# A change to a kernel

A Trainium2 kernel in raw Bass. Each change is traced through the code before it is run; then its result is given, and at the end why.

## The inputs

From the reference program:

~~~python
D_MODEL = 1024
BATCH = 1
SEQ = 256
DEPTH = 2
N_EVEN = (DEPTH + 1) // 2
N_ODD = DEPTH // 2
N_Q_HEADS = 8
N_KV_HEADS = 2
HEAD_DIM = 64
Q_GROUP = N_Q_HEADS // N_KV_HEADS
WINDOW = 128
ATTN_BLOCK = 128
ALIBI_MAX = 8.0
CONV_WIDTH_B = D_MODEL // 2
CONV_GROUPS_B = 8
CONV_K_B = 3
Q_DIM = N_Q_HEADS * HEAD_DIM
KV_DIM = N_KV_HEADS * HEAD_DIM
EVEN_IN = Q_DIM + 2 * KV_DIM + 3 * CONV_WIDTH_B
EVEN_MIX = Q_DIM + CONV_WIDTH_B
EVEN_SPLITS = (Q_DIM, Q_DIM + KV_DIM, Q_DIM + 2 * KV_DIM, Q_DIM + 2 * KV_DIM + CONV_WIDTH_B, Q_DIM + 2 * KV_DIM + 2 * CONV_WIDTH_B)
LRU_WIDTH = D_MODEL
LRU_HEADS = 8
LRU_HEAD_DIM = LRU_WIDTH // LRU_HEADS
CONV_K_C = 4
LRU_C = 8.0
D_FF = (D_MODEL * 7) // 2
N_EXPERTS = 8
TOP_K = 2
MOE_BLOCK = 128
NORM_EPS = 1e-6
NEG_INF = -1e30
ROPE_THETA = 10000.0
Q_BLOCK = 128
BIG = 1e9
NSA_HEADS = 8
NSA_KV_GROUPS = 2
NSA_HEADS_PER_GROUP = NSA_HEADS // NSA_KV_GROUPS
CMP_BLOCK = 32
CMP_STRIDE = 16
CMP_HIDDEN = 256
SLC_BLOCK = 64
SLC_TOPK = 16
def setup_inputs(seed=0):
    out = dict(first_inputs(seed))
    for name, value in second_inputs(seed + 1).items():
        if name != "x":
            out[name + "_2"] = value
    return out
def setup_inputs(seed=0):
    import zlib
    import numpy as np
    out = dict(_drawn_inputs(seed))
    spreads = {}
    factors = {'hy_q_gain': 6.118,
     'hy_k_gain': 2.854,
     'rg_gate_a_b': 50.456,
     'rg_gate_x_b': 28.748,
     'cmp_pos_k_2': 32.298,
     'cmp_pos_v_2': 3.238,
     'diff_lk1_2': 5.555,
     'diff_lk2_2': 8.0,
     'sgu_norm_2': 7.964,
     'b_merge_2': 8.0,
     'hy_sinks': 8.0,
     'diff_subln_2': 2.954}
    for name, (base, spread) in spreads.items():
        noise = np.random.default_rng([zlib.crc32(name.encode()), seed]).standard_normal(out[name].shape)
        drawn = base * np.exp(spread * noise) if base else spread * noise
        out[name] = __import__('jax').numpy.asarray(drawn.astype(out[name].dtype))
    for name, factor in factors.items():
        out[name] = (out[name] * factor).astype(out[name].dtype)
    return out
~~~

## The kernel

This version passes the check below. Parts that the changes do not touch are left out, as marked.

~~~python
import math
from contextlib import ExitStack
import numpy as np
import concourse.bass as bass
from concourse import mybir
F32 = mybir.dt.float32
I32 = mybir.dt.int32
U32 = mybir.dt.uint32
ACT = mybir.ActivationFunctionType
ALU = mybir.AluOpType
AX = mybir.AxisListType
P = 128
D = 1024
KT = D // P
T = 256
TT_ = T // P
# ... lines 17 to 20 left out
SLOTW = 2048
COLS = 256
# ... lines 23 to 25 left out
STEPS_1 = 3584 // COLS
STEPS_2 = 2816 // COLS
# ... lines 28 to 33 left out
FILL = {"blocks": 4, "raw": 2, "gelu": 2, "softmax": 3, "sgu": 2, "end": 1,
        "units": (1, 1, 1, 1, 2, 2, 1, 2, 2, 1, 2, 1, 1)}
HEADS_ORDER = ((10, 11), (0,), (1, 2, 3), (4, 5, 6), (7, 8, 9))
TURN_AT = 9
# ... lines 38 to 45 stand in the diff
TWO_PI = 2.0 * math.pi
RG_ORDER = ["x0", "x1", "x2", "g0", "g1", "x3", "g2", "g3", "y0", "g4", "g5", "y1", "g6", "g7", "y2", "y3"]
def job_starts(layers):
    act = [("gains", 1), ("hy_in", 2), ("params_a", 1), ("params_b", 1), ("hy_heads", 5), ("hy_probs", 6 + 2),
           ("hy_attn", 2),
           ("rg_mix", 4 + 4 + 8)]
# ... lines 52 to 59 stand in the diff
        dve += [(f"norm{4 + 2 * l}", 4), (f"cmp_logits{l}", 2), (f"cmp_pv{l}", 2), (f"sgu{l}", 2),
                (f"pv{l}", 12), (f"branch{l}", 12), (f"norm{5 + 2 * l}", 4)]
    starts = {}
    for jobs in (act, dve):
        n = 0
        for name, count in jobs:
            starts[name] = n
            n += count
            starts[name + "_end"] = n
    return starts
def slot_starts(layers):
    order = [("hy_in", 9), ("hy_out", 4), ("ffn0", 3 * STEPS_1), ("rg_x", 4), ("rg_y", 4), ("rg_out", 4),
             ("moe", MOE_SLOTS * NEXP)]
    for l in range(layers):
        first = FILL["blocks"] // 2
        order += [(f"in{l}", 11), (f"fill_a{l}", first), (f"cmp{l}", 4), (f"fill_b{l}", N_Z + 12 - first),
# ... lines 76 to 82 left out
def fused_two_blocks(nc, ins, out):
    L2 = ins["w_in_2"].shape[0]
    JOB = job_starts(L2)
    SLOT = slot_starts(L2)
    with ExitStack() as ctx:
        def sb(name, shape, dt=F32):
            return ctx.enter_context(nc.sbuf_tensor(name, shape, dt))
        sems = {}
        def sem(name):
            if name not in sems:
                sems[name] = ctx.enter_context(nc.semaphore(name))
            return sems[name]
# ... lines 95 to 98 left out
        PJ = sb("proj", [P, 7680])
        ST = sb("stage", [P, 5120])
        TT = sb("heads_feat", [P, 6144])
# ... lines 102 to 117 left out
        wga = sb("nsa_gate_w", [P, KT, 24])
        GA = sb("nsa_gates", [P, TT_, 24])
        posr = sb("cmp_pos_rows", [32, 2, P])
        posT = sb("cmp_pos_cols", [P, 2, 32])
        cmp_sum = sb("cmp_sum", [P, 64])
        w2k = sb("cmp_w2k", [P, 2, 2, HD])
        w2v = sb("cmp_w2v", [P, 2, HD])
        hid = sb("cmp_hidden", [P, 2, 2, 2 * NCMP])
        hidv = sb("cmp_hidden_rep", [P, 2, 2, 4, 32])
        kcT = sb("cmp_keys", [P, 2 * NCMP])
        VB = sb("cmp_values_diag", [P, 2, 4, HD])
        ps = ctx.enter_context(nc.psum_tensor("ps", [P, 8, 512], F32))
        WS = PJ[:, 0:4096].rearrange("p (b m k n) -> p b m k n", b=2, m=4, k=4)
        RB = [GT[:, 1536 + t * P:1536 + (t + 1) * P] for t in range(TT_)]
        HS = PJ[:, 4096:6144].rearrange("p (m k n) -> p m k n", m=4, k=4)
        PR = (PJ[:, 6144:7680], SG[:, 1024:2560])
# ... lines 134 to 139 stand in the diff
        SUM_BANK = {1: 2, 2: 3, 6: 4, 5: 5, 3: 6, 7: 7}
        FIRST_SUM = TT[:, 0:512]
        SUM_PAIR = [TT[:, 512 + 512 * i:1024 + 512 * i] for i in range(2)]
        GU = SG[:, 2560:3584].rearrange("p (b c) -> p b c", b=2)
        selcur = TT[:, 2720:2720 + TT_ * CAP].rearrange("p (t c) -> p t c", t=TT_)
# ... lines 145 to 151 stand in the diff
        ycur = TT[:, 4096:4096 + D]
        yfeat = TT[:, 5120:5120 + KT * CAP].rearrange("p (d c) -> p d c", d=KT)
# ... lines 154 to 157 left out
        tri = TT[:, 3328:3328 + P]
        ones = TT[:, 3456:3456 + P]
        over_f = small[:, 400:401]
        over_i = sb("overflow_flag", [P, 1], I32)
        BT = PT[:, 1, 0:1024].rearrange("p (i k g n) -> p i k g n", i=2, k=16, g=2)
        BT_PAD = PT[:, 1, 0:1024].rearrange("p (a n) -> p a n", n=16)[:, :, NCMP:16]
        HBS = SC[:, 1, :, :].rearrange("p a b -> p (a b)")[:, 0:4 * CAP].rearrange("p (f c) -> p f c", f=4)
# ... lines 165 to 178 left out
        PJ2 = PJ[:, :].rearrange("p (t c) -> p t c", t=TT_)
        SW = PJ2[:, 0, 0:512].rearrange("p (g s) -> p g s", g=4)
        SWT = PJ2[:, 1, 0:512].rearrange("p (g s) -> p g s", g=4)
        GZ = PJ2[:, :, 1280:2304]
# ... lines 183 to 237 left out
        na = sum(n for _, n in rows_a)
        nb = sum(n for _, n in rows_b)
# ... lines 240 to 248 left out
        HEAD_AT = [4 * g + 2 * (i % 2) + i // 2 for g in range(2) for i in range(4)]
        TWICE = ["norm", "norm"]
        POWER_ORDER = TWICE + ["hy_heads"] + 3 * TWICE + L2 * (TWICE + ["sgu", "diff"] + TWICE) + TWICE
        norm_powers = [i for i, n in enumerate(POWER_ORDER) if n == "norm"]
        probs_full, n = [], 6
        for t in (0, 0, 1, 1):
            n += t + 1
            probs_full.append(n)
        n += 2 + 8
        for l in range(L2):
            n += 1 + 1 + 12 + 1 + 1 + 2 + 1
            halves = sum(FILL[k] for k in ("blocks", "raw", "gelu", "softmax", "sgu")) + FILL["units"][0]
            for u in range(12):
                n += (0, 0, 1, 1)[u % 4] + 1
                probs_full.append(n + (halves + 1) // 2)
                halves += FILL["units"][u + 1]
                n += 4 if u == TURN_AT else 0
            n += 2 + (halves + FILL["end"]) // 2
# ... lines 267 to 279 left out
        def fill_slot(l, c):
            first = FILL["blocks"] // 2
            return SLOT[f"fill_a{l}"] + c if c < first else SLOT[f"fill_b{l}"] + c - first
# ... lines 283 to 296 left out
        def _(sp):
            def load(q, src, shape=None, ecount=None):
                if ecount is not None or q >= SLOTS:
                    sp.wait_ge(sem("slots_used"), q - SLOTS + 1 + (0 if ecount is None else ecount))
# ... lines 301 to 359 left out
            def overflow(wg, wu, wd, steps):
                sp.wait_ge(sem("slots_used"), SLOT["in0"])
# ... lines 362 to 376 left out
            sp.wait_ge(sem("slots_used"), SLOT["ffn0"] + 1)
# ... lines 378 to 420 left out
        def _(pool):
# ... lines 422 to 446 left out
            powers, halves = [0], [0]
# ... lines 448 to 459 left out
                    pool.wait_ge(sem("slots_used"), q + e * MOE_SLOTS - SLOTS + 1)
# ... lines 461 to 501 left out
            def turn(name):
                if name == "norm":
                    t = halves[0] % 2
                    pool.wait_ge(sem("sum_squares"), halves[0] + 1)
# ... lines 506 to 525 left out
        def _(pe):
            n_act, n_dve, n_slot = [0], [0], [0]
            def act_job(emit, slot_job=False):
                n = n_act[0]
                if n >= 2:
                    pe.wait_ge(sem("act_drained"), n - 1)
                emit(ps[:, n % 2, :]).then_inc(sem("slots_used" if slot_job else "act_full"), 1)
                n_act[0] += 1
            def dve_job(emit, slot_job=False):
# ... lines 535 to 537 left out
                emit(ps[:, 2 + n % 2, :]).then_inc(sem("slots_used" if slot_job else "dve_full"), 1)
                n_dve[0] += 1
            def slot():
                q = n_slot[0]
                pe.wait_ge(sem(f"slot_in{q % SLOTS}"), 16 * (q // SLOTS + 1))
                n_slot[0] += 1
                return w_slot(q)
# ... lines 545 to 572 left out
            def h_tok(k, t):
                return hT[:, k, t * P:(t + 1) * P]
            def h_all(k):
                return hT[:, k, :]
# ... lines 577 to 593 left out
            def h_of(i):
                def part(k, t, first):
                    if first and k % 4 == 3:
                        pe.wait_ge(sem("dve_drained"), JOB[f"norm{i}"] + 2 * t + k // 4 + 1)
# ... lines 598 to 612 left out
            def start_stage(i, half, after_ffn=None, turned_yet=False):
# ... lines 614 to 617 left out
                w = [slot().rearrange("p (k n) -> p k n", k=KT)]
                pe.wait_ge(sem("act_drained"), max(n - 1, 0))
                half(h, w[0], banks[0], 0, True)
                norm(i, 1)
                w.append(slot().rearrange("p (k n) -> p k n", k=KT))
                pe.wait_ge(sem("act_drained"), n)
                if after_ffn is not None:
                    pe.wait_ge(sem("last_part_added"), after_ffn)
                half(h, w[1], banks[1], 0, False)
# ... lines 627 to 642 stand in the diff
                    lhs, rhs = (b, a) if by_token else (a, b)
                    for k in range(4):
                        for c in (0, 64):
                            mm = pe.matmul(out_[c:c + 64], lhs[:, k, c:c + 64], rhs[:, k, :],
# ... lines 647 to 653 stand in the diff
                ws = [] if begun is None else begun
                ks = range(KT if begun is None else KT // 2)
                if by_feature:
                    ws = [slot().rearrange("p (k n) -> p k n", k=KT) for c in range(4)]
                    for k in range(KT):
                        for c in range(4):
                            mm = pe.matmul(out_cols(0, c), lhs(k, 0, c == 0), ws[c][:, k, :],
                                           start=(k == 0 and c % 2 == 0), stop=(k == KT - 1), skip_group_check=True)
                    mm.then_inc(sem("y_first_full"), 1)
                for t in range(1 if by_feature else 0, TT_):
                    for c in range(4):
                        if t == 0 and begun is None:
                            ws.append(slot().rearrange("p (k n) -> p k n", k=KT))
# ... lines 667 to 672 left out
                        if t == 1:
                            mm.then_inc(sem("slots_used"), 1)
# ... lines 675 to 680 left out
            def gate_up(q, s, rounds, wait, rhs=hT, n=T, over=""):
                for b in range(2):
# ... lines 683 to 690 left out
                    mm.then_inc(sem("slots_used" + over), 1)
            def seven(q, rounds, z, parts=None, bank=0):
                for b in range(2):
                    w = landed(q + b, rounds).rearrange("p (j k i n) -> p j k i n", j=2, k=4, i=2)
                    if b == 0:
                        pe.wait_ge(sem("up_copied"), z * 2 + 2)
                        if parts is not None:
                            pe.wait_ge(sem("part_added"), parts)
# ... lines 699 to 716 left out
                    mm.then_inc(sem("slots_used"), 1)
            def term(m, w, p, pair, out_, start, stop):
                h = HB[:, p, :, :]
                lhs, rhs = {1: (h[:, 0, 0:P], w[:, 0, 0:512]), 2: (h[:, 1, 0:P], w[:, 1, 0:512]),
# ... lines 721 to 724 left out
            def down_seven(q, s, rounds, ready, copied, first=False):
# ... lines 726 to 733 left out
                mm.then_inc(sem("slots_used"), 1)
            def down_seven_last(q, s, ready, copied, part_bank, after):
# ... lines 736 to 751 left out
                for j in range(2):
                    term(7, w[j], (s + j) % 2, j, ps[:, SUM_BANK[7], :], False, j == 1).then_inc(sem("slots_used"), 1)
                    if after is not None and j == 0:
                        spread(after, 0)
            def down(q, s, rounds, ready, start, stop, over=""):
# ... lines 757 to 764 left out
                mm.then_inc(sem("slots_used" + over), 1)
            def down_last(q, s):
                qs = (q, q + 1)
                w = []
                for t in range(TT_):
                    for j in range(2):
# ... lines 771 to 777 left out
                        if t == 1:
                            mm.then_inc(sem("slots_used"), 1)
# ... lines 780 to 785 left out
                pe.wait_ge(sem("act_drained"), n_act[0])
# ... lines 787 to 793 left out
                    feature_half(h, w[b], ps[:, b, :], 1, b == 0).then_inc(sem("slots_used"), 1)
# ... lines 795 to 822 left out
                pe.wait_ge(sem("act_drained"), n_act[0])
# ... lines 824 to 842 left out
                        mm.then_inc(sem("slots_used"), 1)
# ... lines 844 to 853 left out
                        mm.then_inc(sem("slots_used"), 1)
# ... lines 855 to 942 left out
            units = [0]
# ... lines 944 to 977 left out
                    pe.wait_ge(sem("act_drained"), copied)
# ... lines 979 to 1020 left out
            pe.wait_ge(sem("singles_combined"), N_HY)
# ... lines 1022 to 1025 left out
            pe.wait_ge(sem("act_drained"), JOB["hy_heads_end"])
# ... lines 1027 to 1055 left out
            pe.wait_ge(sem("dve_drained"), JOB["hy_pv_end"])
# ... lines 1057 to 1059 left out
            pe.wait_ge(sem("act_drained"), JOB["hy_attn_end"])
# ... lines 1061 to 1076 left out
            def z_part(k, t, first):
                if first and t == 0:
                    pe.wait_ge(sem("rg_z_ready"), k + 1)
                return TTv[:, k, t * P:(t + 1) * P]
            def router(t):
                def emit(bank):
                    for k in range(KT):
                        if k % 4 == 0:
                            pe.wait_ge(sem("dve_drained"), JOB["norm3"] + 3 * t + k // 4 + 1)
# ... lines 1086 to 1110 left out
            for l in range(L2):
                if l == 0:
                    pe.wait_ge(sem("ffn_out"), 2)
# ... lines 1114 to 1137 stand in the diff
                    return mm
# ... lines 1139 to 1145 stand in the diff
                    for j in js:
                        act_job(transposed(lambda m, t: head_src(2 * j + m, t)))
# ... lines 1148 to 1150 left out
                ws = [slot().rearrange("p (k n) -> p k n", k=KT) for _ in range(4)]
                def emit(bank):
                    for k in range(8):
                        for j in range(4):
                            mm = pe.matmul(bank[32 * j:32 * j + 32, 0:COLS],
                                           BT[:, j // 2, 8 * (j % 2) + k, :, :].rearrange("p g n -> p (g n)"),
                                           ws[j][:, k, :], start=(k == 0), stop=(k == 7))
                            if k == 7 and j < 3:
                                mm.then_inc(sem("slots_used"), 1)
# ... lines 1160 to 1162 left out
                pe.wait_ge(sem("act_drained"), JOB[f"cmp_raw{l}_end"])
# ... lines 1164 to 1191 left out
                pe.wait_ge(sem("act_drained"), JOB[f"cmp_kv{l}"] + 1)
# ... lines 1193 to 1210 left out
                pe.wait_ge(sem("act_drained"), JOB[f"cmp_probs{l}_end"])
# ... lines 1212 to 1250 left out
                for n, i in enumerate(BRANCH_ORDER):
                    if i == 1:
                        pe.wait_ge(sem("act_drained"), JOB[f"mixers{l}_end"])
# ... lines 1254 to 1269 left out
        def _(act):
            n_job = [0]
            n_full = [0]
            def drain(move, q=None):
                n = n_job[0]
                if q is None:
                    n_full[0] += 1
                    act.wait_ge(sem("act_full"), n_full[0])
                else:
                    act.wait_ge(sem("slots_used"), q + 1)
                move(ps[:, n % 2, :]).then_inc(sem("act_drained"), 1)
                n_job[0] += 1
            def copy(out_, in_):
                return act.activation(out_, in_, ACT.Copy)
# ... lines 1284 to 1309 left out
                act.wait_ge(sem("slots_used"), q + 1 + b)
# ... lines 1311 to 1319 left out
                act.wait_ge(sem("slots_used" + over), q + 1)
# ... lines 1321 to 1348 left out
                        act.wait_ge(sem("slots_used"), q0 + 2 + n * 6)
# ... lines 1350 to 1352 left out
                    act.wait_ge(sem("slots_used"), q0 + MOE_SLOTS + e * MOE_SLOTS)
# ... lines 1354 to 1385 left out
            units = [0]
            def attention(kinds, sinks=False, between=None):
# ... lines 1388 to 1403 left out
                for i, (kd, t, g) in enumerate(todo):
                    u = u0 + i
                    for j in range(t + 1):
                        if u >= 2 and j == 0:
                            act.wait_ge(sem("dve_full"), pv_full[u - 2])
                        drain(lambda bank: copy(PT[:, u % 2, j * 512:(j + 1) * 512], bank))
# ... lines 1410 to 1416 left out
            norm(between=lambda: drain(lambda bank: copy(COL[:, 0:n_gains], bank[:, 0:n_gains])))
            load_rows(act, col_a, 0, rows_a[1:], "params_a_in")
            load_rows(act, col_b, P, rows_b, "params_b_in")
            def single(n, q):
                if n >= 2:
                    act.wait_ge(sem("singles_combined"), n - 1)
                act.wait_ge(sem("singles_half_full"), n + 1)
                copy(PR1[n % 2][:, 0:512], ps[:, 4 + 2 * (n % 2), :]).then_inc(sem("singles_copied"), 1)
                act.wait_ge(sem("slots_used"), q + 1)
                copy(PR1[n % 2][:, 512:896], ps[:, 5 + 2 * (n % 2), 0:384]).then_inc(sem("singles_copied"), 1)
            for i in range(2):
                drain(lambda bank: copy(QKV[:, :, i * COLS:(i + 1) * COLS], bank.rearrange("p (t n) -> p t n", t=2)),
                      SLOT["hy_in"] + i)
            for n in range(N_HY):
                single(n, SLOT["hy_in"] + 2 + n)
                if n == 1:
                    drain(lambda bank: copy(COL[:, n_gains:na], bank[:, n_gains:na]))
                elif n == 2:
                    drain(lambda bank: copy(COL[:, P:P + nb], bank[:, 0:nb]))
            act.wait_ge(sem("act_drained"), JOB["params_b_end"])
            act.activation(HCOL[:, 0:na], COL[:, 0:na], ACT.Copy, scale=0.5).then_inc(sem("half_cols"), 1)
            act.activation(HCOL[:, P:P + nb], COL[:, P:P + nb], ACT.Copy, scale=0.5).then_inc(sem("half_cols"), 1)
            act.wait_ge(sem("half_cols"), 2)
            def hy_half(i, m):
                drain(lambda bank: copy(HYC[:, 2 * (HY_ORDER[i] - 3) + m, :], bank[:, 0:T]),
                      SLOT["hy_in"] + i if m else None)
            def hy_head(j):
                drain(lambda bank: copy(TTv[:, 2 * j:2 * j + 2, :], bank.rearrange("p (m n) -> p m n", m=2)))
# ... lines 1445 to 1450 left out
            for j in range(2):
                drain(lambda bank: copy(TTv[:, 8 + 2 * j:10 + 2 * j, :], bank.rearrange("p (m n) -> p m n", m=2)))
# ... lines 1453 to 1457 left out
            def x_part(c):
                drain(lambda bank: copy(RX[:, 2 * c:2 * c + 2, 3:259], bank.rearrange("p (m n) -> p m n", m=2)),
                      SLOT["rg_x"] + c)
            def y_part(c):
# ... lines 1462 to 1464 left out
                drain(move, SLOT["rg_y"] + c)
            def y_tanh(c):
                act.wait_ge(sem("rg_gelu_in"), c + 1)
                g = RG[:, 512 * c:512 * c + 512]
                act.activation(g, g, ACT.Tanh, scale=GELU_C).then_inc(sem("rg_gelu_tanh"), 1)
# ... lines 1470 to 1472 left out
            def gate_part(h):
# ... lines 1474 to 1478 left out
                drain(gates_of)
                act.wait_ge(sem("act_drained"), n_job[0])
# ... lines 1481 to 1506 left out
            for l in range(L2):
# ... lines 1508 to 1522 left out
                def inputs(c, q):
                    drain(lambda bank: copy(PJ2[:, :, c * COLS:(c + 1) * COLS],
                                            bank.rearrange("p (t n) -> p t n", t=2)), q)
# ... lines 1526 to 1532 stand in the diff
                def fill(count):
# ... lines 1534 to 1549 stand in the diff
                        drain(lambda bank: copy(TTv[:, 2 * j:2 * j + 2, :], bank.rearrange("p (m n) -> p m n", m=2)))
                        if j == 1:
# ... lines 1552 to 1555 left out
                drain(lambda bank: copy(CR, bank[:, 0:COLS]), SLOT[f"cmp{l}"] + 3)
                def hidden(bank):
                    v = bank[:, 0:2 * 64].rearrange("p (m i g n) -> p m i g n", m=2, i=2, g=2)
# ... lines 1559 to 1564 stand in the diff
                act.activation(GT[:, 256:376], GT[:, 256:376], ACT.Tanh, scale=GELU_C).then_inc(sem("cmp_gelu_tanh"), 1)
                fill(FILL["gelu"])
                drain(lambda bank: copy(SWT[:, :, :], bank.rearrange("p (g s) -> p g s", g=4)))
                drain(lambda bank: copy(kcT[:, :], bank[:, 0:30]))
                def diag(bank):
                    for g in range(2):
                        for h in range(4):
# ... lines 1572 to 1577 stand in the diff
                act.activation(GZ, GZ, ACT.Tanh, scale=GELU_C).then_inc(sem("sgu_gelu_tanh"), 1)
                fill(FILL["softmax"])
                drain(lambda bank: copy(PT[:, 0, 0:512], bank))
                act.wait_ge(sem("sgu_z_ready"), l + 1)
                for t in range(TT_):
                    act.activation(GZ[:, t, 512:1024], PJ2[:, t, 3328:3840], ACT.Square,
                                   accum_out=vrs[:, t, 0:1]).then_inc(sem("sgu_squares"), 1)
                fill(FILL["sgu"])
                def turned(j):
                    drain(lambda bank: copy(TTv[:, 2 * j:2 * j + 2, :], bank.rearrange("p (m n) -> p m n", m=2)))
                def meanwhile(i):
                    fill(FILL["units"][i + 1])
# ... lines 1590 to 1604 left out
        def _(dve):
# ... lines 1606 to 1612 left out
            def drain(move, q=None, extra=None):
                n = n_job[0]
                if q is None:
                    n_full[0] += 1
                    dve.wait_ge(sem("dve_full"), n_full[0])
                else:
                    dve.wait_ge(sem("slots_used"), q + 1)
                if extra is not None:
                    extra(ps[:, 2 + n % 2, :])
                move(ps[:, 2 + n % 2, :]).then_inc(sem("dve_drained"), 1)
                n_job[0] += 1
# ... lines 1624 to 1632 left out
            def norm(gain, second=None, scaled=True):
                def gained(t):
                    for j in range(2):
                        g = COL[:, gain + 4 * j:gain + 4 * j + 4].unsqueeze(2).to_broadcast([P, 4, P])
                        drain(lambda bank: tt(hT[:, 4 * j:4 * j + 4, t * P:(t + 1) * P],
                                              bank.rearrange("p (m n) -> p m n", m=4), g, ALU.mult))
                def turned(t):
# ... lines 1640 to 1642 left out
                    for j in range(2):
# ... lines 1644 to 1651 left out
                        drain(move)
                if norms[0] == 0:
                    dve.wait_ge(sem("act_drained"), JOB["gains_end"])
# ... lines 1655 to 1664 left out
            def first_half(scale):
                firsts[0] += 1
                dve.wait_ge(sem("y_first_full"), firsts[0])
                y_half(0, scale).then_inc(sem("x_first_ready"), 1)
            def out_stage(scale, name, gain, between=None, scaled=True):
                first_half(scale)
                def second():
                    dve.wait_ge(sem("slots_used"), SLOT[name] + 4)
                    y_half(1, scale).then_inc(sem("out_added"), 1)
# ... lines 1674 to 1684 left out
            def single_sums(n, q):
                dve.wait_ge(sem(f"slot_in{q % SLOTS}"), 16 * (q // SLOTS + 1))
                w = w_slot(q).rearrange("p (j k i n) -> p j k i n", j=2, k=4, i=2)
                ws = (WS_HY if n < N_HY else WS1)[n % 2]
                tt(ws[:, 2, :, :], w[:, 0, :, 0, :], w[:, 0, :, 1, :], ALU.subtract)
                link(tt(ws[:, 0, :, :], w[:, 0, :, 1, :], w[:, 1, :, 1, :], ALU.add))
# ... lines 1691 to 1699 stand in the diff
                tt(o[:, :, 1, :], pr[:, 8:9, :].to_broadcast([P, 2, P]), pr[:, 5:7, :], ALU.add).then_inc(
                    sem("singles_combined"), 1)
# ... lines 1702 to 1711 left out
            def combined(b, z):
                n = z * 4 + 2 * b
                dve.wait_ge(sem(("gate_copied", "up_copied")[b]), z * 2 + 4)
                pr = PR[b].rearrange("p (a n) -> p a n", n=P)
                by_three = PR[b].rearrange("p (a n) -> p a n", n=3 * P)[:, :, 0:P]
                o = GU[:, b, :].rearrange("p (i l n) -> p i l n", i=2, l=2)
                tt(pr[:, 7, :], pr[:, 0, :], pr[:, 4, :], ALU.add).then_inc(sem("products_linked"), 1)
                dve.wait_ge(sem("products_linked"), n + 1)
                tt(pr[:, 8:10, :], pr[:, 7:8, :].to_broadcast([P, 2, P]), by_three[:, 1:3, :], ALU.add).then_inc(
# ... lines 1721 to 1723 left out
                tt(o[:, :, 1, :], pr[:, 8:9, :].to_broadcast([P, 2, P]), pr[:, 5:7, :], ALU.add).then_inc(
# ... lines 1725 to 1729 left out
            def down_sums(p, q, rounds, used, d, ready):
                if used is not None:
                    dve.wait_ge(sem("slots_used"), used)
# ... lines 1733 to 1779 left out
            def step(s, q, done, n=512, over=""):
# ... lines 1781 to 1785 left out
                dve.wait_ge(sem("slots_used" + over), q + 2)
# ... lines 1787 to 1849 left out
                    dve.wait_ge(sem("slots_used"), q0 + 3 * steps)
# ... lines 1851 to 1853 left out
            def moe(meanwhile):
# ... lines 1855 to 1857 left out
                hidden = HBS.rearrange("p f c -> p (f c)")
# ... lines 1859 to 1884 left out
                        dve.wait_ge(sem("slots_used"), q0 + 4 + n * 6)
# ... lines 1886 to 1941 left out
            units = [0]
# ... lines 1943 to 1995 left out
            dve.wait_ge(sem("singles_combined"), 1)
            dve.wait_ge(sem("act_drained"), JOB["hy_in"] + 2)
# ... lines 1998 to 2021 left out
            dve.wait_ge(sem("singles_combined"), N_HY)
            dve.wait_ge(sem("act_drained"), JOB["params_b_end"])
# ... lines 2024 to 2036 left out
                    dve.wait_ge(sem("act_drained"), JOB["hy_probs"] + 4)
# ... lines 2038 to 2087 left out
            for n in range(8):
                dve.wait_ge(sem("act_drained"), JOB["rg_mix"] + RG_ORDER.index(f"x{n // 2}") + 1)
# ... lines 2090 to 2097 left out
            def gelu_of(i):
                y, g = PJ[:, i * 512:(i + 1) * 512], RG[:, i * 512:(i + 1) * 512]
                dve.wait_ge(sem("act_drained"), JOB["rg_mix"] + RG_ORDER.index(f"y{i}") + 1)
# ... lines 2101 to 2141 left out
            def top_two(t):
                dve.wait_ge(sem("rstd_ready"), norm_powers[6 + t] + 1)
                drain(lambda bank: dve.tensor_scalar(lg[:, t, :], bank[:, 0:NEXP], rstd[:, t:t + 1], None, ALU.mult))
# ... lines 2145 to 2156 left out
            def gate_weights():
# ... lines 2158 to 2166 left out
                drain(lambda bank: dve.tensor_reduce(over_f, bank[:, 0:8], AX.X, ALU.max))
                dve.wait_ge(sem("dve_drained"), n_job[0])
                dve.tensor_scalar(over_i[:, :], over_f, float(CAP), None, ALU.is_gt).then_inc(sem("overflow_known"), 1)
            drain(lambda bank: dve.tensor_copy(small[:, 360:376], bank[:, 0:16]))
# ... lines 2171 to 2185 left out
            for l in range(L2):
                lam_init = 0.8 - 0.6 * math.exp(-0.3 * l)
                lv, subln = lrow(l)
# ... lines 2189 to 2204 stand in the diff
                dve.wait_ge(sem("lam_exp"), l + 1)
# ... lines 2206 to 2211 left out
                for n, (c0, nh, dst, dup) in enumerate(((0, 8, 0, False), (768, 2, 1536, True), (1024, 2, 1792, True),
                                                        (1280, 8, 512, False), (1792, 8, 1024, False))):
                    if n == 0:
                        dve.wait_ge(sem("act_drained"), JOB[f"in{l}"] + 2)
                    else:
                        inputs_to((c0 + HD * nh - 1) // COLS)
                    x = PJ2[:, :, c0:c0 + HD * nh].rearrange("p t (h d) -> p t h d", d=HD)
# ... lines 2219 to 2233 left out
                for i, c0 in enumerate((512, 640)):
                    o = STv[:, :, 2048 + 256 * i:2304 + 256 * i].rearrange("p t (g a d) -> p t g a d", a=2, d=HD)
                    x = PJ2[:, :, c0:c0 + 128].rearrange("p t (g d) -> p t g d", d=HD)
                    link(dve.tensor_copy(o[:, :, :, 0, :], x))
                    dve.tensor_copy(o[:, :, :, 1, :], x).then_inc(sem("dup_ready"), 1)
# ... lines 2239 to 2244 stand in the diff
                    for g in range(2):
                        src = TTv[:, 20 + 2 * i + g, :].rearrange("p (n j a) -> p n j a", j=8, a=2)
# ... lines 2247 to 2254 left out
                tri = GT[:, 0:512].rearrange("p (g s) -> p g s", g=4)
                link(dve.tensor_scalar(tri, causal[:, P:T].unsqueeze(1).to_broadcast([P, 4, P]), 0.0, 0.5, ALU.is_equal,
# ... lines 2257 to 2262 stand in the diff
                gelu_in(hf, gi).then_inc(sem("cmp_gelu_in"), 1)
                dve.wait_ge(sem("cmp_gelu_tanh"), l + 1)
# ... lines 2265 to 2267 left out
                for m in range(2):
# ... lines 2269 to 2274 stand in the diff
                    def logits(bank):
# ... lines 2276 to 2280 left out
                    drain(logits)
                dve.wait_ge(sem("dve_drained"), n_job[0])
# ... lines 2283 to 2289 stand in the diff
                link(dve.reciprocal(csm, csm))
# ... lines 2291 to 2296 left out
                stt(z, GZ, 1.0, z, ALU.add, ALU.mult).then_inc(sem("sgu_z_ready"), 1)
                for t in range(TT_):
                    drain(lambda bank: tt(OS[:, t, 0:512].rearrange("p (h d) -> p h d", d=HD),
# ... lines 2300 to 2309 left out
                for t in range(TT_):
# ... lines 2311 to 2315 left out
                    drain(move)
                def finish(kd, t, g, b):
                    if kd < 2:
                        link(tt(rin[:, b, :], rin[:, b, :], gav[:, t, 4 * g:4 * g + 4, kd + 1], ALU.mult))
                        tmp = GT[:, 0:256]
                        drain(lambda bank: tt(tmp.rearrange("p (h d) -> p h d", d=HD),
# ... lines 2322 to 2333 left out
                    drain(lambda bank: tt(tmp, bank.rearrange("p (h d) -> p h d", d=P),
# ... lines 2335 to 2349 left out
                for n, i in enumerate(BRANCH_ORDER):
                    if n == 0:
                        dve.wait_ge(sem("act_drained"), JOB[f"probs{l}_end"])
                    elif n == 1:
                        dve.wait_ge(sem("act_drained"), JOB[f"fill_end{l}_end"])
                    for c in range(4):
# ... lines 2356 to 2358 left out
                        drain(lambda bank: stt(tmp, g, 1.0, bank.rearrange("p (m t) -> p m t", m=2), ALU.add, ALU.mult),
# ... lines 2360 to 2397 left out
~~~

## The check

Each version is built for the chip and then run in the instruction-level simulator with its race detector on. The run must end, and the outputs must be finite and agree with the reference within bounds. A version can fail by a data race, a semaphore race, a deadlock, NaN or inf, wrong values, a read of memory that it has not written, or a refusal by the build. The simulator fills memory that was never written with NaN and refuses most reads of bytes that still belong to an earlier tile.

## Change 1, to the kernel above

~~~diff
--- before.py
+++ after.py
@@ -38,8 +38,9 @@
 BRANCH_ORDER = (0, 2, 1)
 N_Z = 4
 N_HY = 5
+N_IN = 9 + N_Z
 assert sum(FILL["units"]) + sum(n for k, n in FILL.items() if k != "units") == 2 * (N_Z + 12)
-assert FILL["blocks"] + FILL["raw"] + FILL["gelu"] >= 2 * N_Z
+assert FILL["blocks"] + FILL["raw"] + FILL["gelu"] == 2 * N_Z
 assert FILL["blocks"] == len(HEADS_ORDER) - 1 and FILL["blocks"] % 2 == 0
 ROWS_IN = 2 * 5 + 2
 GELU_C = math.sqrt(2.0 / math.pi)
@@ -52,8 +53,8 @@
     dve = [("norm0", 4), ("hy_pv", 4), ("norm1", 4), ("norm2", 4),
            ("norm3", 5), ("router", 1), ("ranks", 2)]
     for l in range(layers):
-        act += [(f"in{l}", 3), (f"pos{l}", 1), (f"heads{l}", 2), (f"fill_blocks{l}", 10 + FILL["blocks"]),
-                (f"cmp_raw{l}", 1), (f"fill_raw{l}", FILL["raw"]), (f"hidden{l}", 1), (f"fill_gelu{l}", FILL["gelu"]), (f"sgu_w{l}", 1),
+        act += [(f"in{l}", 3), (f"pos{l}", 1), (f"heads{l}", 2), (f"heads_more{l}", 10),
+                (f"cmp_raw{l}", 1), (f"hidden{l}", 1), (f"sgu_w{l}", 1),
                 (f"cmp_kv{l}", 2), (f"fill_softmax{l}", FILL["softmax"]), (f"cmp_probs{l}", 1),
                 (f"fill_sgu{l}", FILL["sgu"]), (f"probs{l}", 18 + sum(FILL["units"]) + 4),
                 (f"fill_end{l}", FILL["end"]), (f"mixers{l}", 2)]
@@ -134,6 +135,8 @@
         WS1 = [SG[:, i * 2048:(i + 1) * 2048].rearrange("p (m k n) -> p m k n", m=4, k=4) for i in range(2)]
         WS_HY = [x.rearrange("p (m k n) -> p m k n", m=4, k=4) for x in (SG[:, 2048:4096], TT[:, 4096:6144])]
         HS1 = SG[:, 4096:6144].rearrange("p (m k n) -> p m k n", m=4, k=4)
+        held_more = sb("held_more", [P, SLOTW])
+        PRZ = held_more[:, 0:1536]
         PR1 = [TT[:, i * 1536:(i + 1) * 1536] for i in range(2)]
         WT = (SG[:, 3584:5632].rearrange("p (m n) -> p m n", m=4), ST[:, 2560:4608].rearrange("p (m n) -> p m n", m=4))
         HA = (SG[:, 5632:6144].rearrange("p (m n) -> p m n", m=4), ST[:, 4608:5120].rearrange("p (m n) -> p m n", m=4))
@@ -145,7 +148,7 @@
         SELG = PJ[:, 0:TT_ * NEXP * CAP].rearrange("p (t e c) -> p t e c", t=TT_, e=NEXP)
         held = [PT[:, :, :].rearrange("p a n -> p (a n)"), ST[:, 2048:4096]] + [
             SG[:, i * SLOTW:(i + 1) * SLOTW] for i in range(3)] + [PJ[:, 1536 + i * SLOTW:1536 + (i + 1) * SLOTW] for i in range(3)]
-        more_held = [TT[:, 4096:4096 + SLOTW], sb("held_more", [P, SLOTW])[:, :]]
+        more_held = [TT[:, 4096:4096 + SLOTW], held_more[:, :]]
         GM = TT[:, 0:NEXP * T]
         hcur = TT[:, 2048:2048 + KT * CAP].rearrange("p (k c) -> p k c", k=KT)
         gcur = TT[:, 3072:3072 + T]
@@ -627,16 +630,21 @@
                 half(h, w[0], banks[0], 1, True).then_inc(sem("slots_used"), 1)
                 half(h, w[1], banks[1], 1, False).then_inc(sem("slots_used"), 1)
                 n_act[0] += 2
-            def single(n, by_token):
-                w = slot().rearrange("p (j k i n) -> p j k i n", j=2, k=4, i=2)
+            single_w = [None]
+            def single(n, by_token, parts=(0, 1)):
+                if parts[0] == 0:
+                    single_w[0] = slot().rearrange("p (j k i n) -> p j k i n", j=2, k=4, i=2)
+                w = single_w[0]
                 ws = (WS_HY if n < N_HY else WS1)[n % 2]
-                if n >= 2:
+                if n >= 2 and parts[0] == 0:
                     pe.wait_ge(sem("singles_copied"), 2 * (n - 1))
                 for m, (a, b) in enumerate((
                         (w[:, 0, :, 0, :], hT[:, 0:4, 0:P]), (w[:, 1, :, 0, :], hT[:, 4:8, 0:P]),
                         (w[:, 1, :, 1, :], HS1[:, 3, :, :]), (ws[:, 0, :, :], HS1[:, 0, :, :]),
                         (ws[:, 1, :, :], HS1[:, 1, :, :]), (ws[:, 3, :, :], hT[:, 4:8, P:2 * P]),
                         (ws[:, 2, :, :], HS1[:, 2, :, :]))):
+                    if m // 4 not in parts:
+                        continue
                     if m == 3:
                         pe.wait_ge(sem("singles_summed"), n + 1)
                     out_ = ps[:, 4 + 2 * (n % 2) + m // 4, m % 4 * P:(m % 4 + 1) * P]
@@ -647,7 +655,8 @@
                                            start=(m % 4 == 0 and k == 0), stop=(k == 3), skip_group_check=True)
                     if m == 3:
                         mm.then_inc(sem("singles_half_full"), 1)
-                mm.then_inc(sem("slots_used"), 1)
+                if parts[-1] == 1:
+                    mm.then_inc(sem("slots_used"), 1)
             def out_cols(t, c):
                 return ps[:, 4 + 2 * t + c // 2, (c % 2) * COLS:(c % 2 + 1) * COLS]
             def out_stage(i, lhs, by_feature=False, begun=None):
@@ -1114,24 +1123,27 @@
                 start_stage(4 + 2 * l, token_half, 1 + l if l else None, l > 0)
                 pe.wait_ge(sem("in_tokens_summed"), l + 2)
                 for c in range(2, 11):
-                    single(N_HY + 9 * l + c - 2, True)
+                    single(N_HY + N_IN * l + c - 2, True)
                 pe.wait_ge(sem("small_w_in"), 16 * 9 * (l + 1))
                 act_job(token_major(h_tok, wga, 24))
                 filled, fill_w = [0], [None]
                 def fill(count):
                     for _ in range(count):
                         c, m = filled[0] // 2, filled[0] % 2
+                        filled[0] += 1
+                        if c < N_Z:
+                            single(N_HY + N_IN * l + 9 + c, True, (m,))
+                            continue
                         if m == 0:
                             assert n_slot[0] == fill_slot(l, c)
                             fill_w[0] = slot().rearrange("p (k n) -> p k n", k=KT)
                         w = fill_w[0]
                         def emit(bank):
                             for k in range(KT):
-                                lhs, rhs = (h_tok(k, m), w[:, k, :]) if c < N_Z else (w[:, k, m * P:(m + 1) * P], h_all(k))
-                                mm = pe.matmul(bank[:, 0:COLS], lhs, rhs, start=(k == 0), stop=(k == KT - 1))
+                                mm = pe.matmul(bank[:, 0:T], w[:, k, m * P:(m + 1) * P], h_all(k), start=(k == 0),
+                                               stop=(k == KT - 1))
                             return mm
                         act_job(emit, m == 1)
-                        filled[0] += 1
                 def pos(bank):
                     for i in range(2):
                         mm = pe.transpose(bank[:, i * 32:(i + 1) * 32], posr[:, i, :], ident[0:32, 0:32])
@@ -1139,7 +1151,7 @@
                 act_job(pos)
                 pe.wait_ge(sem("rope_ready"), 5 * (l + 1))
                 pe.wait_ge(sem("dup_ready"), 2 * (l + 1))
-                pe.wait_ge(sem("singles_combined"), N_HY + 9 * (l + 1))
+                pe.wait_ge(sem("singles_combined"), N_HY + N_IN * l + 9)
                 def head_src(i, t):
                     return PJ2[:, t, i * P:(i + 1) * P] if i < 4 else STv[:, t, (i - 4) * P:(i - 3) * P]
                 for n, js in enumerate(HEADS_ORDER):
@@ -1526,7 +1538,7 @@
                 for c in range(2):
                     inputs(c, SLOT[f"in{l}"] + c)
                 for c in range(2, 11):
-                    single(N_HY + 9 * l + c - 2, SLOT[f"in{l}"] + c)
+                    single(N_HY + N_IN * l + c - 2, SLOT[f"in{l}"] + c)
                 drain(lambda bank: act.activation(GA[:, :, :], bank[:, 0:48].rearrange("p (t n) -> p t n", t=2),
                                                   ACT.Tanh, scale=0.5))
                 filled = [0]
@@ -1534,16 +1546,25 @@
                     for _ in range(count):
                         i, m = filled[0] // 2, filled[0] % 2
                         c = i - N_Z
+                        filled[0] += 1
+                        if c < 0:
+                            n = N_HY + N_IN * l + 9 + i
+                            if m == 0:
+                                act.wait_ge(sem("singles_combined"), n)
+                                act.wait_ge(sem("singles_half_full"), n + 1)
+                            else:
+                                act.wait_ge(sem("slots_used"), fill_slot(l, i) + 1)
+                            copy(PRZ[:, 512 * m:512 + 384 * m],
+                                 ps[:, 4 + 2 * (n % 2) + m, 0:512 - 128 * m]).then_inc(sem("singles_copied"), 1)
+                            continue
                         def gate_part(bank):
                             return act.activation(SGv[:, 2 * c + m, :], bank[:, 0:T], ACT.Tanh, scale=0.5,
                                                   bias=half("b_merge_2", 24 * l + 2 * c + m))
-                        def z_part(bank):
-                            z = bank[:, 0:COLS]
-                            copy(PJ2[:, m, 2816 + COLS * i:2816 + COLS * (i + 1)], z)
-                            return act.activation(GZ[:, m, COLS * i:COLS * (i + 1)], z, ACT.Square,
-                                                  scale=math.sqrt(0.044715))
-                        drain(z_part if c < 0 else gate_part, fill_slot(l, i) if m else None)
-                        filled[0] += 1
+                        drain(gate_part, fill_slot(l, i) if m else None)
+                def z_squares(j):
+                    act.wait_ge(sem("singles_combined"), N_HY + N_IN * l + 11 + 2 * j)
+                    act.activation(GZ[:, :, 512 * j:512 * (j + 1)], PJ2[:, :, 2816 + 512 * j:2816 + 512 * (j + 1)],
+                                   ACT.Square, scale=math.sqrt(0.044715)).then_inc(sem("z_squared"), 1)
                 drain(lambda bank: copy(posT[:, :, :], bank[:, 0:64].rearrange("p (i j) -> p i j", i=2)))
                 for n, js in enumerate(HEADS_ORDER):
                     for j in js:
@@ -1559,6 +1580,7 @@
                     for i in range(2):
                         x = copy(hid[:, i, :, :].rearrange("p m (g n) -> p m g n", g=2), v[:, :, i, :, 0:NCMP])
                     return x
+                z_squares(0)
                 fill(FILL["raw"])
                 drain(hidden)
                 act.wait_ge(sem("cmp_gelu_in"), l + 1)
@@ -1572,6 +1594,7 @@
                             x = copy(VB[32 * h:32 * h + 32, g, h, :], bank[32 * h:32 * h + 32, g * HD:(g + 1) * HD])
                     return x
                 drain(diag)
+                z_squares(1)
                 act.wait_ge(sem("cmp_shifted"), l + 1)
                 act.activation(GT[:, 0:512], GT[:, 0:512], ACT.Exp).then_inc(sem("cmp_exp"), 1)
                 act.wait_ge(sem("sgu_gelu_in"), l + 1)
@@ -1691,9 +1714,10 @@
                 link(tt(ws[:, 1, :, :], ws[:, 0, :, :], w[:, 0, :, 0, :], ALU.subtract))
                 tt(ws[:, 3, :, :], w[:, 1, :, 0, :], ws[:, 1, :, :], ALU.subtract).then_inc(sem("singles_summed"), 1)
             def single_out(n, o):
+                buf = PRZ if n >= N_HY and (n - N_HY) % N_IN >= 9 else PR1[n % 2]
                 dve.wait_ge(sem("singles_copied"), 2 * n + 2)
-                pr = PR1[n % 2].rearrange("p (a n) -> p a n", n=P)
-                by_three = PR1[n % 2].rearrange("p (a n) -> p a n", n=3 * P)[:, :, 0:P]
+                pr = buf.rearrange("p (a n) -> p a n", n=P)
+                by_three = buf.rearrange("p (a n) -> p a n", n=3 * P)[:, :, 0:P]
                 link(tt(pr[:, 7, :], pr[:, 0, :], pr[:, 4, :], ALU.add))
                 link(tt(pr[:, 8:10, :], pr[:, 7:8, :].to_broadcast([P, 2, P]), by_three[:, 1:3, :], ALU.add))
                 tt(o[:, :, 0, :], by_three[:, 0:4:3, :], pr[:, 1:3, :], ALU.add)
@@ -2189,16 +2213,16 @@
                 norm(at["attn_norm_2"] + 8 * l, second)
                 token_sums(HS1, "in_tokens_summed")
                 for c in (2, 3):
-                    single_sums(N_HY + 9 * l + c - 2, SLOT[f"in{l}"] + c)
+                    single_sums(N_HY + N_IN * l + c - 2, SLOT[f"in{l}"] + c)
                 done = [2]
                 def inputs_to(c):
                     while done[0] <= c:
                         d = done[0]
-                        single_out(N_HY + 9 * l + d - 2, PJ2[:, :, d * COLS:(d + 1) * COLS].rearrange("p t (i n) -> p i t n", i=2))
+                        single_out(N_HY + N_IN * l + d - 2, PJ2[:, :, d * COLS:(d + 1) * COLS].rearrange("p t (i n) -> p i t n", i=2))
                         if d + 2 < 11:
-                            single_sums(N_HY + 9 * l + d, SLOT[f"in{l}"] + d + 2)
+                            single_sums(N_HY + N_IN * l + d, SLOT[f"in{l}"] + d + 2)
                         done[0] += 1
-                    dve.wait_ge(sem("singles_combined"), N_HY + 9 * l + c - 1)
+                    dve.wait_ge(sem("singles_combined"), N_HY + N_IN * l + c - 1)
                 link(tt(GT[:, 0:128].rearrange("p (a d) -> p a d", a=2), lv[:, 0:4:2, :], lv[:, 1:4:2, :], ALU.mult))
                 dve.tensor_reduce(lamt[:, 0:2], GT[:, 0:128].rearrange("p (a d) -> p a d", a=2), AX.X, ALU.add).then_inc(
                     sem("lam_arg"), 1)
@@ -2239,6 +2263,13 @@
                 inputs_to(10)
                 dve.wait_ge(sem("act_drained"), JOB[f"in{l}_end"])
                 link(dve.tensor_scalar(GA[:, :, :], GA[:, :, :], 1.0, 0.5, ALU.add, ALU.mult))
+                def z_sums(i):
+                    single_sums(N_HY + N_IN * l + 9 + i, fill_slot(l, i))
+                def z_out(i):
+                    single_out(N_HY + N_IN * l + 9 + i, PJ2[:, :, 2816 + COLS * i:2816 + COLS * (i + 1)].rearrange(
+                        "p t (i n) -> p i t n", i=2))
+                z_sums(0)
+                z_sums(1)
                 dve.wait_ge(sem("act_drained"), JOB[f"heads{l}_end"])
                 dve.memset(BT_PAD, 0.0).then_inc(sem("cmp_blocks_ready"), 1)
                 for i in range(2):
@@ -2257,6 +2288,10 @@
                                        ALU.mult))
                 tt(SW, SW, tri, ALU.mult).then_inc(sem("sgu_w_masked"), 1)
                 dve.wait_ge(sem("sgu_w_masked"), l + 1)
+                z_out(0)
+                z_sums(2)
+                z_out(1)
+                z_sums(3)
                 dve.wait_ge(sem("act_drained"), JOB[f"hidden{l}_end"])
                 hf = hid[:, :, :, :].rearrange("p i m n -> p (i m n)")
                 gi = GT[:, 256:376]
@@ -2269,6 +2304,8 @@
                     src = hid[:, 1, m, :].rearrange("p (g n) -> p g n", g=2)
                     r = dve.tensor_copy(hidv[:, m, :, :, 0:NCMP], src.unsqueeze(2).to_broadcast([P, 2, 4, NCMP]))
                     r.then_inc(sem("cmp_hidden_ready"), 1)
+                z_out(2)
+                z_out(3)
                 link(dve.memset(GT[:, 0:512], 0.0))
                 pc = GT[:, 0:512].rearrange("p (t h n) -> p t h n", t=2, n=32)[:, :, :, 0:NCMP]
                 for par in range(2):
@@ -2283,7 +2320,7 @@
                 link(dve.tensor_reduce(cmx, pc, AX.X, ALU.max))
                 tt(pc, pc, cmx.unsqueeze(3).to_broadcast([P, 2, 8, NCMP]), ALU.subtract).then_inc(sem("cmp_shifted"), 1)
                 z = PJ2[:, :, 2816:3840]
-                dve.wait_ge(sem("act_drained"), JOB[f"fill_gelu{l}_end"])
+                dve.wait_ge(sem("z_squared"), 2 * (l + 1))
                 stt(GZ, GZ, 1.0, z, ALU.add, ALU.mult).then_inc(sem("sgu_gelu_in"), 1)
                 dve.wait_ge(sem("cmp_exp"), l + 1)
                 link(dve.tensor_reduce(csm, pc, AX.X, ALU.add))
~~~

### Trace

**1. Hunks in order.**
- Constants: N_IN = 13; the assert becomes FILL blocks+raw+gelu == 8.
- JOB: `fill_blocks`, `fill_raw` and `fill_gelu` leave the ACT job list (8 jobs per layer); heads_more = 10.
- `held_more` is allocated earlier; PRZ is its columns 0:1536.
- PE `single` gains `parts`, on banks 4+2(n%2) and the next.
- PE `fill`: for c < 4 it calls `single` in halves instead of `act_job`.
- The PE wait before the heads is N_HY+13l+9.
- ACT `fill`: z halves are copied to PRZ with `singles_copied`; new `z_squares`, semaphore `z_squared`.
- DVE: `single_out` chooses PRZ; z_sums and z_out are placed; the GZ wait becomes `z_squared` 2(l+1).

**2. Shapes and weight layout.** `(j k i n)` with 2,4,2,128 is 2048 columns, the same bytes as `(k n)` with 8,256, so z weights suit `single`. The ACT copies: m=0 writes PRZ 0:512 from 512 columns; m=1 writes 512:896 from 0:384. DVE then writes blocks 7 to 9, columns 896:1280. by_three spans 4*384 = 1536, so it fits. Output i=3 is PJ2 columns 3584:3840, the end of the row.

**3. PSUM in the split single.** Each part starts its own bank at m%4==0, once per 64-partition half, so the start flags still clear the region of each bank. Part 0 waits `singles_copied >= 2*(n-1)`, which covers both copies of n-2, the previous user of those banks. For l=0, z0 is n=14, banks 4,5; z1 is n=15, banks 6,7; z2 waits 30 copies, those of n=0..14. Closed.

**4. WS1 reuse.** z0 shares its sums buffer with input 7 and z1 with input 8. Both were combined by `inputs_to(10)`, whose `single_out` waits both copies, the second of which follows the last matmul. z_sums(2) follows z_out(0), and z_sums(3) follows z_out(1). HS1 and WS1 lie in SG, where the tanh gates write only from fill c=4 on, after ACT waited for z3's `slots_used`. No overlap is seen.

**5. PRZ.** For z1, ACT waits `singles_combined >= n`, meaning z0 is combined, before overwriting. For z0 it waits for all nine inputs. DVE waits 2n+2 copies. The single buffer holds.

**6. Could the z chain itself deadlock?** The visible group order suggests heads (10,11), (0), z0a, (1,2,3), z0b, (4,5,6), z1a, (7,8,9), z1b; the exact fill calls are left out. z1a on ACT needs z_out(0), which follows the SW masking on DVE. SW overlays q columns whose transposes are jobs 0 and 1, already drained by then. z_sums(2) needs slot fill_b 0, available once z0's slot is used, and that needs neither z2 nor z_out(1). z2a needs z_out(1); z3a needs z_out(2), placed after `cmp_hidden_ready`; ACT has already issued the tanh that it depends on. z_squares(0) waits for z0,z1 and z_squares(1) for z2,z3. No cycle appears here.

**7. GZ.** z_squares writes PJ2 1280:2304, old inputs whose rope reads precede z_out on DVE; PE also waited for `rope_ready` before the heads. DVE's GZ read now waits two `z_squared` increments per layer. Closed.

**8. Which counts mirrored the removed ACT jobs?** In the old fill every z half was an `act_job`: m=0 incremented `act_full`, m=1 incremented `slots_used`. Eight halves gave four `act_full` per layer. The new `single` increments `singles_half_full` and `slots_used`, never `act_full`. ACT's own `n_full` advances only in `drain`, so ACT and PE agree. JOB loses exactly 8 jobs. The static list `probs_full` remains to be tested.

**9. probs_full by hand.** It is unchanged:
`n += 1 + 1 + 12 + 1 + 1 + 2 + 1`
`halves = sum(FILL[k] for k in ("blocks", "raw", "gelu", "softmax", "sgu")) + FILL["units"][0]`
The 19 match the non-slot ACT jobs: gates, pos, 12 heads, hidden, SWT, two kv, cmp_probs. The halves are 4+2+2+3+2+1 = 14, and `(halves + 1) // 2` = 7 is the number of m=0 halves. So the list predicts `act_full`, including the z halves. After the change only 14-8 = 6 halves are act jobs there, giving 3. With n0 the count before layer 0, unit 0's entry is n0+19+1+7 = n0+27, while PE has reached n0+23 once it has issued that unit.

**10. Other units.** At u=1, halves are 15: the list says 19+2+8 = 29 against a real 25. At u=11 it is still 4 too high. The end-of-layer line adds (halves+1)//2 with the same 8 included, so layer 1 is 8 too high.

**11. What does a wait on it do?** The line consuming `probs_full` is left out. The entry names the `act_full` value after a unit's probability transposes, which fits a wait before a two-deep probability buffer is rewritten for unit u+2. From unit 0, PE can add only unit 1's one job and about one m=0 fill before it needs unit 2's probabilities: at most about n0+25, below 27. In layer 1 the excess is 8, while one following unit brings at most two transposes and a fill, plus four at TURN_AT. The producer of unit 2 would wait for increments that PE can issue only after that producer runs.

**12. Would a too-high wait be harmless instead?** Only if the consumer were far behind PE, but PE depends on that consumer for each unit. Here a too-high threshold creates no race; it stops progress.

**13. Weighing.** The z arithmetic, buffers and banks close. The stale `act_full` prediction is 4 high in layer 0 and 8 in layer 1. The forecast is a hang in the first attention units of layer 0; the uncertainty is the unseen consuming line.

Verdict before the run: it deadlocks (chance of passing: 9 in 100).

### Result

The version deadlocked.

~~~text
DeadlockException: Deadlock detected!
simulate(): machine quiescent with 23 timeline(s) still parked — deadlock:
  core 0 I-1122: parked on SemWait { wait: SyncWait { sync_type: semaphore, id: 136, ant_name: Some("ms_ready"), wait_mode: sem_ge_imm, wait_value: Some(5), wait_reg: None }, receive_overhead_ns: 35 }
  core 0 I-12597: parked on SemWait { wait: SyncWait { sync_type: semaphore, id: 140, ant_name: Some("act_full"), wait_mode: sem_ge_imm, wait_value: Some(108), wait_reg: None }, receive_overhead_ns: 7 }
  core 0 I-733: parked on SemWait { wait: SyncWait { sync_type: semaphore, id: 109, ant_name: Some("slots_used"), wait_mode: sem_ge_imm, wait_value: Some(501), wait_reg: None }, receive_overhead_ns: 0 }
[cut]
~~~

## Trying a fix

Steps 9 and 10 found it: `probs_full` still counts z halves. The `act_full` wait of 108 equals the stale entry for unit 0 of layer 1, whose right value is 100. The stop therefore comes one layer later than forecast. The message names no engine and is cut.

~~~diff
--- before.py
+++ after.py
@@ -261,5 +261,5 @@
         for l in range(L2):
             n += 1 + 1 + 12 + 1 + 1 + 2 + 1
-            halves = sum(FILL[k] for k in ("blocks", "raw", "gelu", "softmax", "sgu")) + FILL["units"][0]
+            halves = FILL["softmax"] + FILL["sgu"] + FILL["units"][0]
             for u in range(12):
                 n += (0, 0, 1, 1)[u % 4] + 1
~~~

The new assert makes blocks, raw and gelu exactly the eight z halves, so softmax, sgu and units hold every remaining act job. Unit 0 then gets n0+23, and the end-of-layer line adds 12 instead of 16, which also mends layer 1. Eight is even, so the rounding keeps its parity. Lower thresholds could expose a race if a count were short, but they equal what PE issues. A second fault in layer 1 may still be hidden. Chance of passing: 88 in 100.

The patched version passed the check.

The pass bears out the stale `halves` as the deadlock; the patched version was not run on a chip. It cures this and gives up nothing of the change. "they equal what PE issues" is false: the printed jobs give 24 before layer 0, the list 22. So "right value is 100" should be 102. The patch leaves the list 2 below PE's count, as it was in the first version, which passed; the line that waits on the list is left out, so only the pass speaks for the lower thresholds. "every remaining act job" omits `FILL["end"]`.

## Why change 1 failed

The rule comes from the code and the message: the count of a `wait_ge` must be reachable without work that itself depends on what follows the wait. Before the change each z pair's first half was an `act_job` that raised `act_full`, so the terms in `halves` matched real increments. A chip would hang too if nothing else increments `act_full`; in the printed code only `act_job` does.

The trace in hindsight. Step 9 decided it: `halves` kept the z fills that no longer raise `act_full`.
Step 9's "n0+27, while PE has reached n0+23" takes one n0 for both. The list begins at 22. PE begins at 24: 36 printed ACT jobs before layer 0, less 12 that raise `slots_used` (two of `hy_in`, two of `hy_half`, eight of `rg_mix`). The calls of `hy_half` are left out; its two follow from the nine `hy_in` slots less two for the drains to `QKV` and five for `single`. So it is 49 against 47: 2 high, not 4.
Step 10's "29 against a real 25" is 51 against 49, and its "4 too high" and "8 too high" are likewise 2 and 6, and so is step 11's "In layer 1 the excess is 8", which is 6.
Step 11's "below 27" fails for the same reason: its own reach of 25 above 24 is 49, the threshold.
Step 13's "4 high in layer 0 and 8 in layer 1" and "a hang in the first attention units of layer 0" are false: the parked wait is layer 1's first entry.
Step 11 rested on the left-out consumer, step 6 on left-out fill calls. Step 12's "it stops progress" is too strong: in layer 0 the wait was 2 high and was still met.

To carry over. When jobs move to another semaphore, recompute every static list that predicts the old semaphore's count, including its starting value, and carry the offset through each layer to find which wait first becomes unreachable.
